# A change to a kernel

A Trainium2 kernel in raw Bass. Each change is traced through the code before it is run; then its result is given, and at the end why.

## The inputs

From the reference program:

~~~python
D_MODEL = 1024
BATCH = 1
SEQ = 1024
DEPTH = 2
GRID_W = 64
CTX_LEN = 256
EPS = 1e-6
F_GROUPS = 4
F_GDIM = 64
F_WIDTH = F_GROUPS * F_GDIM
NA_HEADS = 8
HEAD_DIM = 64
NA_WIDTH = NA_HEADS * HEAD_DIM
NA_WIN_R = 8
NA_WIN_C = 16
ATTN_SCALE = HEAD_DIM ** -0.5
ROPE_BASE = 10000.0
ROPE_HALF = HEAD_DIM // 2
ROPE_PER_AXIS = HEAD_DIM // 4
CONV_WIDTH = 256
CONV_K = 3
N_BRANCH = 3
COL_F = 0
COL_Q = COL_F + F_WIDTH
COL_K = COL_Q + NA_WIDTH
COL_V = COL_K + NA_WIDTH
COL_CX = COL_V + NA_WIDTH
COL_CB = COL_CX + CONV_WIDTH
COL_CC = COL_CB + CONV_WIDTH
COL_G = COL_CC + CONV_WIDTH
IN_WIDTH = COL_G + N_BRANCH * D_MODEL
N_EXPERTS = 16
N_GROUPS = 4
EXPERTS_PER_GROUP = N_EXPERTS // N_GROUPS
TOPK_GROUPS = 1
TOP_K = 2
D_EXPERT = 512
MOE_BLOCK = 128
kernel_name = 'hybrid_fourier_na_conv_grouped_moe_dit'
_drawn_inputs = setup_inputs
def setup_inputs(seed: int = 0) -> dict:
    key = jax.random.key(seed)
    ks = jax.random.split(key, 24)
    D = D_MODEL
    def nrm(k, shape, scale):
        return jax.random.normal(k, shape, jnp.float32) * scale
    return {
        'x': nrm(ks[0], (BATCH, SEQ, D), 1.0),
        'c': nrm(ks[1], (BATCH, D), 1.0),
        'ctx': nrm(ks[2], (BATCH, CTX_LEN, D), 1.0),
        'c_ctx': nrm(ks[3], (D,), 1.0),
        'ada_w': nrm(ks[4], (DEPTH, D, 6 * D), 0.5 * D ** -0.5),
        'ada_b': nrm(ks[5], (DEPTH, 6 * D), 0.02),
        'norm1_g': 1.0 + nrm(ks[6], (DEPTH, D), 0.05),
        'w_in': nrm(ks[7], (DEPTH, D, IN_WIDTH), D ** -0.5),
        'qn_g': 1.0 + nrm(ks[8], (DEPTH, HEAD_DIM), 0.05),
        'kn_g': 1.0 + nrm(ks[9], (DEPTH, HEAD_DIM), 0.05),
        'rpb': nrm(ks[10], (DEPTH, NA_HEADS, 2 * NA_WIN_R - 1, 2 * NA_WIN_C - 1), 0.2),
        'conv_w': nrm(ks[11], (DEPTH, CONV_K, CONV_WIDTH), CONV_K ** -0.5),
        'w_f': nrm(ks[12], (DEPTH, F_WIDTH, D), F_WIDTH ** -0.5),
        'w_na': nrm(ks[13], (DEPTH, NA_WIDTH, D), NA_WIDTH ** -0.5),
        'w_cv': nrm(ks[14], (DEPTH, CONV_WIDTH, D), CONV_WIDTH ** -0.5),
        'w_o': nrm(ks[15], (DEPTH, D, D), D ** -0.5),
        'norm2_g': 1.0 + nrm(ks[16], (DEPTH, D), 0.05),
        'router_w': nrm(ks[17], (D, N_EXPERTS), D ** -0.5),
        'router_b': nrm(ks[18], (N_EXPERTS,), 0.01),
        'w1': nrm(ks[19], (DEPTH, N_EXPERTS, D, D_EXPERT), D ** -0.5),
        'w3': nrm(ks[20], (DEPTH, N_EXPERTS, D, D_EXPERT), D ** -0.5),
        'w2': nrm(ks[21], (DEPTH, N_EXPERTS, D_EXPERT, D), D_EXPERT ** -0.5),
    }
def setup_inputs(seed=0):
    import zlib
    import numpy as np
    out = dict(_drawn_inputs(seed))
    spreads = {}
    factors = {'qn_g': 5.909, 'kn_g': 5.512, 'rpb': 6.499}
    for name, (base, spread) in spreads.items():
        noise = np.random.default_rng([zlib.crc32(name.encode()), seed]).standard_normal(out[name].shape)
        drawn = base * np.exp(spread * noise) if base else spread * noise
        out[name] = __import__('jax').numpy.asarray(drawn.astype(out[name].dtype))
    for name, factor in factors.items():
        out[name] = (out[name] * factor).astype(out[name].dtype)
    return out
~~~

## The kernel

This version passes the check below. Parts that the changes do not touch are left out, as marked.

~~~python
import concourse.bass as bass
from concourse import mybir
from contextlib import ExitStack
import numpy as np
F32 = mybir.dt.float32
F32R = mybir.dt.float32r
I32 = mybir.dt.int32
ALU = mybir.AluOpType
ACT = mybir.ActivationFunctionType
AX = mybir.AxisListType
P = 128
D = 1024
# ... lines 13 to 20 left out
NT = (SEQ + CTX) // P
# ... lines 22 to 57 left out
A_X = 0
A_H = A_X + NT * D
A_ATT = A_H + NT * D
# ... lines 61 to 68 left out
    def __init__(self, sem, base=0):
        self.sem, self.base, self.n = sem, base, 0
# ... lines 71 to 76 left out
def hybrid_backbone(nc, a, out):
    with ExitStack() as es:
        def sb(name, shape, dt=F32):
            return es.enter_context(nc.sbuf_tensor(name, shape, dt))
        wide = [es.enter_context(nc.psum_tensor(f"wide{i}", [P, 1024], F32)) for i in range(2)]
        banks = [w[:, 512 * i:512 * i + 512] for w in wide for i in range(2)]
# ... lines 83 to 89 left out
        ident = sb("ident", [P, P])
# ... lines 91 to 93 left out
        state = dict(
            nc=nc, a=a, out=out, banks=banks, wide=wide, vec=vec, mod=mod, scale1=scale1, ident=ident, eps=eps_col,
# ... lines 96 to 111 left out
        def sem(name):
            n = names["used"]
            names["used"] += 1
            assert n < STAGE_SEMS
            return stage_semaphores.enter_context(
                nc.semaphore(f"{name}_{names['stage']}", num=sets[names["stage"] % 2][n]))
# ... lines 118 to 130 left out
        def place(at, *dims, dtype=F32):
            skip = at % 8
            start, n = at - skip, int(np.prod(dims)) + skip
            assert start + n <= ARENA
            if (start, n, dtype) not in placed:
                kind = "part" if dtype == F32R else "place"
                placed[start, n, dtype] = nc.alloc_sbuf_tensor_at(f"{kind}_{start}_{n}", [P, n], dtype,
                                                                  offset=arena_base + 4 * start)
            return shaped(placed[start, n, dtype][:, skip:n], dims)
# ... lines 140 to 142 left out
        state["sem"], state["place"], state["clear_last"] = sem, place, clear_last
# ... lines 144 to 159 left out
PLAN_BEFORE = 97
# ... lines 161 to 168 left out
RT_TOTAL = RT_ROW + 1
# ... lines 170 to 173 left out
def keep_turning(s, pe, bank, count):
    for _ in range(count):
        pe.matmul(bank[:, 0:P], s["ident"][:], s["ident"][:], start=True, stop=True)
# ... lines 177 to 180 left out
def apart(eng, passed):
    eng.sem_inc(passed, 1)
class Modulations:
    CH = 12
    def __init__(self, s, first, count, weights, rows, order=None):
        self.s, self.weights, self.rows = s, weights, rows
        self.chunks = order or range(first, first + count)
        sem = s["sem"]
        self.loaded = [sem(f"ada_w_loaded_{i}") for i in range(len(weights))]
        self.product, self.copied = sem("mod_product"), sem("mod_rows_copied")
        self.turned, self.kept = sem("mod_turned"), sem("mod_kept")
# ... lines 192 to 215 left out
            dve.tensor_copy(self.rows[32 * j:32 * j + 2], self.s["banks"][6][32 * j:32 * j + 2, :])\
# ... lines 217 to 225 left out
    def keep(self, dve, i):
        layer, chunk = divmod(self.chunks[i], self.CH)
        dve.wait_ge(self.turned, i + 1)
        at = V_ADAB + layer * 48 + 4 * chunk
        dve.tensor_tensor(self.s["mod"][:, layer, 4 * chunk:4 * chunk + 4, :],
                          self.s["banks"][7][:, 0:8].rearrange("p (t w) -> p t w", w=2),
                          self.s["vec"][:, at:at + 4].unsqueeze(2).broadcast_to([P, 4, 2]), ALU.add)\
            .then_inc(self.kept, 1)
FIRST_CHUNKS = 4
CONV_CHUNKS = 2
GATE_CHUNKS = 2 * Modulations.CH - FIRST_CHUNKS - CONV_CHUNKS
# ... lines 237 to 244 left out
def arrive_and_project(s, layer, last):
    nc, sem, place, part, vec, mod, banks = (s[k] for k in ("nc", "sem", "place", "part", "vec", "mod", "banks"))
    HI, LO, U = part(A_H, NT, KD, P), part(A_X, NT, KD, P), place(A_U, NT, F_WIDTH)
    X, XN = place(A_H, NT, D), place(A_X, NT, D)
# ... lines 249 to 251 left out
    at = A_ATT
# ... lines 253 to 265 left out
    at = A_ATT + 26624
# ... lines 267 to 320 left out
    with nc.Block() as block:
        @block.sync
        def _(sp):
            s["clear_last"](sp)
            if layer == 0:
                def load_x(t):
                    rows = s["a"]["x"][0][t * P:(t + 1) * P] if t < NTX else \
                        s["a"]["ctx"][0][(t - NTX) * P:(t - NTX + 1) * P]
                    sp.dma_start(X[:, t], rows).then_inc(s_x[t], 16)
# ... lines 330 to 346 left out
            else:
# ... lines 348 to 350 left out
                for t in range(NT):
# ... lines 352 to 354 left out
                    if t == 3:
                        for q in range(NTX, NT):
                            sp.dma_start(X[:, q], s["x_rows"][q * P:(q + 1) * P]).then_inc(s_x[q], 16)
# ... lines 358 to 379 left out
        def _(pe):
# ... lines 381 to 383 left out
            def turn(t):
# ... lines 385 to 389 left out
                for h in range(2):
                    for j in range(4):
                        mm = pe.transpose(banks[4 + 2 * (t % 2) + h][:, j * P:(j + 1) * P],
                                          XN[:, t, (4 * h + j) * P:(4 * h + j + 1) * P], s["ident"][:])
# ... lines 394 to 479 left out
        def _(act):
# ... lines 481 to 489 left out
            def measure(t):
                if layer:
                    act.wait_ge(s_up, t + 1)
                    act.dma_start(s["x_rows"][t * P:(t + 1) * P], X[:, t]).then_inc(s_xst[t % 4], 16)
# ... lines 494 to 499 left out
                act.activation(to, X[:, t], ACT.Square, accum_out=sq[:, t:t + 1]).then_inc(s_x2, 1)
# ... lines 501 to 520 left out
            if layer == 0:
# ... lines 522 to 526 left out
                act.dma_start(s["ident"][:], s["a"]["consts"][:, C_ID:C_ID + P]).then_inc(s_small, 16)
# ... lines 528 to 591 left out
        def _(dve):
# ... lines 593 to 596 left out
            def update(t):
# ... lines 598 to 603 left out
                dve.tensor_tensor(X[:, t], X[:, t], XN[:, t], ALU.add).then_inc(s_up, 1)
            def scale(t):
# ... lines 606 to 610 left out
                dve.scalar_tensor_tensor(XN[:, t], X[:, t], rstd[:, t:t + 1], gain[w], ALU.mult, ALU.mult)\
                    .then_inc(s_a, 1)
            def norm(t):
# ... lines 614 to 617 left out
                dve.tensor_tensor(XN[:, t], XN[:, t], shift[w], ALU.add).then_inc(s_xn, 1)
# ... lines 619 to 627 left out
            if layer == 0:
# ... lines 629 to 651 left out
                dve.tensor_tensor(XN[:, 0], XN[:, 0], shift[0], ALU.add).then_inc(s_xn, 1)
# ... lines 653 to 684 left out
            for m, (c, t) in enumerate(second):
# ... lines 686 to 696 left out
                dve.tensor_reduce(ssum[:, b], sqb[b].rearrange("p (h d) -> p h d", d=HD), AX.X,
                                  ALU.add).then_inc(s_ss, 1)
# ... lines 699 to 716 left out
        def _(pool):
# ... lines 718 to 720 left out
            for m, (c, t) in enumerate(second):
# ... lines 722 to 733 left out
                if t < NTX:
                    rots += 2
                    pool.wait_ge(s_rot, rots)
                    pool.tensor_tensor(res[r], res[r], rot[b], ALU.add).then_inc(s_res, 1)
                else:
                    pool.sem_inc(s_res, 1)
# ... lines 740 to 750 left out
def conv_branch(s, layer, last):
    nc, sem, place, vec, banks = s["nc"], s["sem"], s["place"], s["vec"], s["banks"]
# ... lines 753 to 760 left out
    at = A_ATT + 4096 + 512
# ... lines 762 to 768 left out
    if layer == 0:
        ada = Modulations(s, FIRST_CHUNKS, CONV_CHUNKS, [place(A_ATT, KD, 512)],
# ... lines 771 to 784 left out
    with nc.Block() as block:
        @block.sync
        def _(sp):
            s["clear_last"](sp)
            if layer == 0:
                for i in range(CONV_CHUNKS):
                    ada.load(sp, i)
# ... lines 792 to 795 left out
            if layer == 0:
                sp.wait_ge(ada.product, CONV_CHUNKS)
# ... lines 798 to 801 left out
        def _(pe):
            turn = None
            for n, (j, (t0, tn, _)) in enumerate(work):
# ... lines 805 to 809 left out
                for q in range(3):
# ... lines 811 to 818 left out
                    if turn is not None:
                        ada.turn(pe, turn)
                        turn = None
                    if 3 * n + q in ada_at:
                        turn = ada_at[3 * n + q]
                        ada.multiply(pe, turn)
            if layer == 0:
                pe.wait_ge(ada.kept, CONV_CHUNKS)
# ... lines 827 to 845 left out
        def _(dve):
# ... lines 847 to 851 left out
            if layer == 0:
                ada.clear_rows(dve)
            keep = None
            done = Count(s_y)
            for n, (j, (t0, tn, off)) in enumerate(work):
                for q in range(3):
                    if q == 2:
                        dve.wait_ge(s_x, n + 1)
                        multiplied(dve, n, 2)
                        if n == NW:
                            dve.wait_ge(s_y, done.now())
                        dve.tensor_tensor(u[:, off + t0:off + t0 + tn], banks[3 * (n % 2) + 2][:, 0:tn],
                                          xc[n % 2][:, 0:tn], ALU.mult).then_inc(s_u, 1)
                    if keep is not None:
                        ada.keep(dve, keep)
                        keep = None
                    if 3 * n + q in ada_at:
                        keep = ada_at[3 * n + q]
                        ada.copy(dve, keep)
# ... lines 871 to 873 left out
                for t0, tn, off in segs:
                    w = [vec[:, V_CONV + layer * 6 + j * 3 + i:V_CONV + layer * 6 + j * 3 + i + 1] for i in range(3)]
                    yy = y[:, t0:t0 + tn]
                    if done.n:
                        dve.wait_ge(s_y, done.now())
                    done.up(dve.tensor_scalar(yy, u[:, off:off + tn], w[0], None, ALU.mult))
                    for i in (1, 2):
                        dve.wait_ge(s_y, done.now())
                        done.up(dve.scalar_tensor_tensor(yy, u[:, off + i:off + i + tn], w[i], yy,
                                                         ALU.mult, ALU.add))
                    dve.wait_ge(s_y, done.now())
                    dve.wait_ge(s_g, n + 1)
                    done.up(dve.tensor_tensor(YC[:, j, t0:t0 + tn], yy, YC[:, j, t0:t0 + tn], ALU.mult))
            if layer == 0:
                dve.wait_ge(ada.kept, CONV_CHUNKS)
            dve.wait_ge(s_y, done.now())
def fourier_branch(s, layer, last):
    nc, sem, place, banks = s["nc"], s["sem"], s["place"], s["banks"]
    U, FT = place(A_U, NT, F_WIDTH), place(A_FT, 2, TOK)
    H = SEQ // 2
    at = A_R
# ... lines 895 to 901 left out
    at = A_R + 16384
# ... lines 903 to 908 left out
    with nc.Block() as block:
# ... lines 910 to 971 left out
        def _(dve):
            for ct in range(2):
                dve.wait_ge(s_fm, ct + 1)
                dve.wait_ge(s_odd, ct + 1)
                dve.tensor_tensor(FT[:, ct, 0:H], banks[4 + 2 * ct][:, 0:H], odd[ct], ALU.add).then_inc(s_f, 1)
# ... lines 977 to 986 left out
    place = s["place"]
# ... lines 988 to 1000 left out
    to = attention_inputs(s)[2][(pair * 6 + k) % 3]
# ... lines 1002 to 1004 left out
def attention(s, layer, last):
    nc, sem, place, banks, wide, ident = s["nc"], s["sem"], s["place"], s["banks"], s["wide"], s["ident"]
    ATT = place(A_ATT, PAIRS, TOK)
    at = A_R
# ... lines 1009 to 1018 left out
    at = A_QK + 2 * TOK + 3 * BIAS_SLOT
# ... lines 1020 to 1062 left out
    with nc.Block() as block:
        @block.sync
        def _(sp):
# ... lines 1066 to 1086 left out
            sp.sem_inc(s_q, 16 * NQD)
            sp.sem_inc(s_k, 16)
            sp.sem_inc(s_bias[0], 32)
# ... lines 1090 to 1112 left out
        def _(pe):
            def turn(pair, half):
# ... lines 1115 to 1121 left out
                for bank, src, of in ((0, qs, q_tiles), (2, ks, k_tiles)):
                    for i, t in enumerate(of):
                        mm = pe.transpose(banks[bank + i // 4][:, i % 4 * P:(i % 4 + 1) * P], src[:, t], ident[:])
                    if of:
                        mm.then_inc(s_kt, 1)
                    else:
                        pe.sem_inc(s_kt, 1)
# ... lines 1129 to 1148 left out
            def turn_probs(n):
                k = KEYS // P if local(n) else CTX // P
                for h in range(2):
# ... lines 1152 to 1154 left out
                    for m in range(min(k, 4)):
                        mm = pe.transpose(banks[4 + h][:, m * P:(m + 1) * P], pr[n % 2][h][:, m * P:(m + 1) * P],
                                          ident[:])
                    mm.then_inc(s_t[h], 1)
            def turn_rest(n):
# ... lines 1160 to 1163 left out
                if k > 4:
                    for h in range(2):
                        pe.transpose(banks[6][:, h * P:(h + 1) * P], pr[n % 2][h][:, 4 * P:5 * P], ident[:])
                ri = st[n % 4][:, 6:8].unsqueeze(2).broadcast_to([P, 2, 64])
                for h in range(2):
                    mm = pe.matmul(banks[6][64 * h:64 * h + 64, 2 * P:3 * P], ri[:, h], ident[:], start=True, stop=True)
# ... lines 1170 to 1185 left out
            done, turns = 0, 0
            for step, (what, i, half) in enumerate(steps):
# ... lines 1188 to 1190 left out
                if done:
                    pe.wait_ge(s_bi, 2 * done)
# ... lines 1193 to 1200 left out
                done += 1
# ... lines 1202 to 1214 left out
        def _(dve):
# ... lines 1216 to 1221 left out
            def add_bias(n):
# ... lines 1223 to 1228 left out
                for h in range(2):
# ... lines 1230 to 1236 left out
                    dve.tensor_tensor_reduce(out=pr[n % 2][h][:, 0:w], in0=wide[h][:, 0:w], in1=to_add, scale=1.0,
                                             scalar=-3e38, op0=ALU.add, op1=ALU.max,
# ... lines 1239 to 1285 left out
        def _(act):
            def copy_queries(pair, half, turns):
# ... lines 1288 to 1290 left out
                elif last:
                    act.sem_inc(s_qc, 1)
# ... lines 1293 to 1327 left out
def load_gate_weights(s, sp, layer, chunk, q, loaded):
    at, n = q * KD + sum(BRANCH_KS[:q]), KD + BRANCH_KS[q]
    sp.dma_start(s["place"](GATE_W_AT[q], n, P), s["a"]["w_gates"][layer, bass.ds(chunk, 1), :, at:at + n]
# ... lines 1331 to 1333 left out
def gates_and_merge(s, layer, last):
    nc, sem, place, banks, part = s["nc"], s["sem"], s["place"], s["banks"], s["part"]
# ... lines 1336 to 1339 left out
    at = A_R + KD * TOK
    wb = [place(GATE_W_AT[q], KD + branches[q][1], P) for q in range(3)]
    wlo = [part(GATE_W_AT[q], KD, P) for q in range(3)]
    whi = [part(at + 4608 + q * 1024, KD, P) for q in range(3)]
    at += 4608 + 3072
    whole = 2 if last else 0
    if last:
        tail = NTX * D
        src_hi = [part(A_R + KD * SEQ, 2, SEQ), (part(A_H + tail, 2, SEQ), part(A_X + tail, 2, SEQ))]
        src_lo = [part(A_FT, 2, TOK), part(A_ATT, PAIRS, TOK)]
        bhi = [part(A_ATT, PAIRS, TOK)[:, 0:1, SEQ:TOK], part(A_ATT, PAIRS, TOK)[:, 1:3, SEQ:TOK]]
        blo = [part(GATE_W_AT[q], KD + branches[q][1], P)[:, KD:] for q in range(2)]
        s_shi, s_slo, s_bhi, s_blo = sem("branches_hi"), sem("branches_lo"), sem("branch_weights_hi"), \
            sem("branch_weights_lo")
    sg = [place(at + i * 512, 512) for i in range(2)]
    prod = [place(at + 1024 + i * 512, 512) for i in range(2)]
    spans = [(0, 512), (512, 512)] + ([] if last else [(1024, 256)])
    NS = len(spans)
    s_w = [sem(f"gate_w_loaded_{q}") for q in range(3)]
    s_whi, s_wlo = sem("weights_hi"), sem("weights_lo")
    s_gm, s_bm, s_sg, s_pr, s_mg = sem("gate_product"), sem("branch_product"), sem("gate_ready"), sem("gated"), sem("merged")
    s_pool, s_wo = sem("gpsimd_passed"), sem("w_o_loaded")
    s_zero, s_fill = sem("zeros"), sem("slots_filled")
    zeros = place(ARENA - D, D)
# ... lines 1364 to 1375 stand in the diff
        return src_hi[0][:, k] if q == 0 else src_hi[1][k // 2][:, k % 2]
    def pairs_of(x):
        return x.rearrange("p (a b) n -> p a (b n)", b=2)
    def first_ada(i, b, q):
        return i * 3 + (3 * b + q + FIRST_CHUNKS + CONV_CHUNKS)
    def ada_steps(i, b, q, n):
        return i * 48 + (48 * b + 16 * q + n + 1)
    def chunks(eng, body, between=None):
        with eng.Fori(0, KD - 3, 2) as i:
            for b in range(2):
                body(i, b, False, ada)
        if between is not None:
            between()
        for b in range(2):
            body(KD - 2, b, b == 1, False)
    with nc.Block() as block:
        @block.sync
        def _(sp):
            s["clear_last"](sp)
            sp.sem_inc(s_w[0], 16)
            sp.sem_inc(s_w[2], 16)
            load_gate_weights(s, sp, layer, 0, 1, s_w[1])
            with sp.Fori(1, KD, 1) as i:
                for q in range(3):
# ... lines 1400 to 1413 left out
        def _(pe):
            pe.sem_inc(s_bm, U)
            def body(i, b, final, modulate):
                for n, (q, span) in enumerate(work):
                    t0, tn = spans[span]
                    src, ks = branches[q]
                    if span == 0:
                        pe.wait_ge(s_w[q], i * 16 + (b * 16 + 16))
                        pe.wait_ge(s_whi, i * 3 + (b * 3 + q + 1))
                        pe.wait_ge(s_wlo, i * 3 + (b * 3 + q + 1))
                    pe.wait_ge(s_pr, i * U + (b * U + n + 1))
                    for k in range(KD):
                        mm = split_product(pe, by_tile(banks[2 * (n % 3)][:, 0:tn]), (whi[q][:, k, :], wlo[q][:, k, :]),
                                           (tiles_of(HI, k, t0, tn), tiles_of(LO, k, t0, tn)), k == 0, k == KD - 1)
                    mm.then_inc(s_gm, 1)
                    if q < whole:
                        if span == 0:
                            pe.wait_ge(s_slo, (2, 6)[q])
                            pe.wait_ge(s_blo, i * 2 + (b * 2 + q + 1))
                        for k in range(ks):
                            mm = split_product(pe, banks[2 * (n % 3) + 1][:, 0:tn],
                                               (bhi[q][:, k // 2, k % 2 * P:k % 2 * P + P], blo[q][:, k]),
                                               (high(q, k)[:, t0:t0 + tn], src_lo[q][:, k, t0:t0 + tn]),
                                               k == 0, k == ks - 1)
                    for k in range(ks if q >= whole else 0):
                        mm = pe.matmul(banks[2 * (n % 3) + 1][:, 0:tn], wb[q][:, KD + k, :], src[:, k, t0:t0 + tn],
                                       start=k == 0, stop=k == ks - 1)
# ... lines 1441 to 1454 stand in the diff
            def round_weights(i, q):
                act.wait_ge(s_w[q], i * 16 + 16)
                act.activation(whi[q], wb[q][:, 0:KD], ACT.Copy).then_inc(s_whi, 1)
                if q < whole:
                    act.activation(bhi[q], pairs_of(wb[q][:, KD:]), ACT.Copy).then_inc(s_bhi, 1)
            def load_piece(i, b, q, p):
                act.wait_ge(s_ac, ada_steps(i, b, q, max(4 * p - 4, 0)))
                act.dma_start(pieces[p % 2], ada_w[bass.ds(first_ada(i, b, q), 1), :, 2 * p:2 * p + 2]
                              .rearrange("o p k n -> p (o k) n")).then_inc(s_pl[p % 2], 16)
            def body(i, b, final, modulate):
                for n, (q, span) in enumerate(work):
                    tn, m = spans[span][1], b * U + n
                    if modulate and n == 0 and b == 0:
                        load_piece(i, b, q, 0)
                        load_piece(i, b, q, 1)
                    if span == 0 and not (final and q == 2):
                        round_weights(i + (b + (q + 1) // 3), (q + 1) % 3)
                    act.wait_ge(s_gm, i * U + (m + 1))
                    act.wait_ge(s_pr, i * U + (m + 2))
                    act.activation(sg[m % 2][:, 0:tn], banks[2 * (n % 3)][:, 0:tn], ACT.Sigmoid).then_inc(s_sg, 1)
                    if modulate and span == 0:
                        load_piece(i, b, q, 2)
                        load_piece(i, b, q, 3)
                    if modulate and span == 1 and (b, q) != (1, 2):
                        for p in range(2):
                            act.wait_ge(s_ac, ada_steps(i, b, q, 12 + 4 * p))
                            load_piece(i, b + (q + 1) // 3, (q + 1) % 3, p)
            round_weights(0, 0)
            for q in range(whole):
                for k in range(branches[q][1]):
                    act.activation(high(q, k), branches[q][0][:, k, 0:SEQ], ACT.Copy).then_inc(s_shi, 1)
            chunks(act, body)
        @block.vector
        def _(dve):
            def leave_weights(i, q):
                dve.wait_ge(s_whi, i * 3 + (q + 1))
                dve.tensor_tensor(wlo[q], wb[q][:, 0:KD], whi[q].bitcast(F32), ALU.subtract).then_inc(s_wlo, 1)
                if q < whole:
                    dve.wait_ge(s_bhi, i * 2 + (q + 1))
                    dve.tensor_tensor(pairs_of(blo[q]), pairs_of(wb[q][:, KD:]), bhi[q].bitcast(F32), ALU.subtract)\
                        .then_inc(s_blo, 1)
            def add_piece(i, b, q, p):
                dve.wait_ge(s_pl[p % 2], i * 96 + (96 * b + 32 * q + 16 * (p // 2) + 16))
                for kk in range(2):
                    for w in range(2):
                        n = 4 * p + 2 * kk + w
                        col = s["silu"][:, 2 * p + kk, w:w + 1]
                        if n >= 2:
                            dve.wait_ge(s_ac, ada_steps(i, b, q, n - 1))
                            dve.scalar_tensor_tensor(sums[:, w], pieces[p % 2][:, kk], col, sums[:, w], ALU.mult, ALU.add)\
                                .then_inc(s_ac, 1)
# ... lines 1506 to 1513 stand in the diff
                for n, (q, span) in enumerate(work):
                    (t0, tn), m = spans[span], b * U + n
                    if span == 0 and not (final and q == 2):
                        leave_weights(i + (b + (q + 1) // 3), (q + 1) % 3)
                    if modulate and span < 2:
                        add_piece(i, b, q, 2 * span)
                        add_piece(i, b, q, 2 * span + 1)
                    dve.wait_ge(s_sg, i * U + (m + 1))
                    dve.wait_ge(s_bm, i * U + (m + U + 1))
                    if q == 0:
                        to = MERGED[:, bass.ds(i + b, 1), t0:t0 + tn].rearrange("p o n -> p (o n)")
                    else:
                        c = b * 2 * NS + n - NS
                        to = prod[c % 2][:, 0:tn]
                        dve.wait_ge(s_mg, i * (2 * NS) + (c + 1))
                    dve.tensor_tensor(to, banks[2 * (n % 3) + 1][:, 0:tn], sg[m % 2][:, 0:tn], ALU.mult)\
                        .then_inc(s_pr, 1)
                    if modulate and span == 2:
                        keep_mods(i, b, q)
# ... lines 1533 to 1539 stand in the diff
                    dve.wait_ge(s_shi, 2 * q + k + 1)
                    dve.tensor_tensor(src_lo[q][:, k, 0:SEQ], branches[q][0][:, k, 0:SEQ], high(q, k).bitcast(F32),
# ... lines 1542 to 1553 stand in the diff
                    if q == 0:
                        continue
                    t0, tn = spans[span]
                    c = b * 2 * NS + n - NS
                    pool.wait_ge(s_pr, i * U + (b * U + n + 4))
                    pool.wait_ge(s_mg, i * (2 * NS) + (c + 2))
                    to = MERGED[:, bass.ds(i + b, 1), t0:t0 + tn].rearrange("p o n -> p (o n)")
                    apart(pool, s_pool)
                    pool.tensor_tensor(to, to, prod[c % 2][:, 0:tn], ALU.add).then_inc(s_mg, 1)
            pool.sem_inc(s_mg, 2)
            chunks(pool, body, clear)
            pool.wait_ge(s_mg, 2 + KD * NS * 2)
def broadcast_columns(s, pe, columns, bank):
    for j, col in enumerate(columns):
        mm = pe.matmul(bank[:, j * P:(j + 1) * P], col.broadcast_to([P, P]), s["ident"][:], start=True, stop=True)
    return mm
def mix_and_route(s, layer, last):
    nc, sem, place, vec, mod, banks, part = (s[k] for k in ("nc", "sem", "place", "vec", "mod", "banks", "part"))
    NQ = NTX if last else NT
    NW = 1 if last else 2
    MERGED, MLO, MHI = merged_rows(s, last), part(A_R, KD, SEQ if last else TOK), part(A_H, NT, KD, P)
    at = A_R + KD * TOK
    wo = [place(A_ATT, KD, 512), place(at, KD, 512)]
    wlo = [part(A_ATT, KD, 512), part(at, KD, 512)]
    whi = [part(A_ATT + 4096, KD, 512), part(at + 4096, KD, 512)]
    g1 = place(A_ATT + 8192, 2, D)
    X, H2 = [place(i * D, D) for i in range(3)], [place((3 + i) * D, D) for i in range(3)]
    mul, add = place(6 * D, 2, D), place(8 * D, 2, D)
    HT2 = [place(A_H + t * D, KD, P) for t in range(NQ)]
    junk = [place(A_H + t * D, D) for t in range(NQ)]
    at = A_R + KD * TOK + 8192
# ... lines 1585 to 1588 left out
    ones = place(at + KD * EXP + RT_TOTAL, P)
# ... lines 1590 to 1595 left out
        at, size = free[0], int(np.prod(dims))
# ... lines 1597 to 1605 left out
    nb, acc, nbr, cmp, cols, before = cell(8), cell(EXP), cell(EXP), cell(EXP), cell(8), cell(EXP)
# ... lines 1607 to 1612 left out
    s_b, s_bc, s_sh, s_mul, s_one = sem("mod_rows"), sem("mod_rows_copied"), sem("scale2"), sem("scale2_gain"), \
        sem("ones")
# ... lines 1615 to 1633 left out
    with nc.Block() as block:
        @block.sync
        def _(sp):
            s["clear_last"](sp)
            def load_x(t):
# ... lines 1639 to 1642 left out
                sp.dma_start(X[t % 3], rows).then_inc(s_xl[t % 3], 16)
# ... lines 1644 to 1654 left out
            for t in range(NQ):
# ... lines 1656 to 1665 left out
                sp.dma_start(to[t * P:(t + 1) * P], X[t % 3]).then_inc(s_xst[t % 3], 16)
# ... lines 1667 to 1683 left out
        def _(pe):
# ... lines 1685 to 1705 left out
            def turn(t):
# ... lines 1707 to 1711 left out
                for h in range(2):
                    if t == NQ - 1 and h:
                        pe.wait_ge(s_h2, NQ + 1)
                    for j in range(4):
                        mm = pe.transpose(banks[4 + h][:, j * P:(j + 1) * P],
                                          H2[t % 3][:, (4 * h + j) * P:(4 * h + j + 1) * P], s["ident"][:])
# ... lines 1718 to 1729 left out
            def rank(p):
                if p == 0:
                    pe.wait_ge(s_one, 1)
# ... lines 1733 to 1738 left out
                pe.matmul(banks[7][:, EXP:2 * EXP], ones, M[p % 2][:, 0], start=False, stop=False)
                pe.matmul(banks[7][:, 0:2 * EXP].rearrange("p (t e) -> p t e", e=EXP), ones,
# ... lines 1741 to 1769 left out
            pe.matmul(banks[6][0:EXP, 32:33], MS[(NQ // 2 - 1) % 2], ones[:, 0:1], start=True, stop=True).then_inc(s_cnt, 1)
# ... lines 1771 to 1775 left out
            for j in range(2):
                mm = pe.matmul(banks[5][0:1, j * P:(j + 1) * P], cols[:, j:j + 1], s["ident"][:], start=True, stop=True)
# ... lines 1778 to 1780 left out
        def _(act):
# ... lines 1782 to 1798 left out
            def square_half(h):
                t, cs = NQ - 1, slice(h * 512, (h + 1) * 512)
                act.wait_ge(s_x, order(t, h) + 1)
                act.activation(junk[t - 1 + h][:, cs], X[t % 3][:, cs], ACT.Square, accum_out=sqh[:, h:h + 1]).then_inc(s_sq, 1)
# ... lines 1803 to 1816 left out
            def norm(t):
                act.wait_ge(s_x, updated(t))
                act.activation(junk[t], X[t % 3], ACT.Square, accum_out=sq[:, t:t + 1]).then_inc(s_sq, 1)
# ... lines 1820 to 1822 left out
            def copy_rows(n):
                v, w, h = broadcasts[n]
                act.wait_ge(s_b, n + 1)
                act.activation((g1, mul, add)[v][:, w, h * 512:(h + 1) * 512], banks[4 + n % 4][:], ACT.Copy)\
# ... lines 1827 to 1851 left out
        def _(dve):
# ... lines 1853 to 1860 left out
            def update(t, h):
# ... lines 1862 to 1869 left out
                dve.tensor_tensor(X[t % 3][:, cs], X[t % 3][:, cs], tmp[n % 2], ALU.add).then_inc(s_x, 1)
            def norm(t):
# ... lines 1872 to 1879 left out
                for h in range(parts):
                    cs = slice(h * D // parts, (h + 1) * D // parts)
                    dve.scalar_tensor_tensor(H2[t % 3][:, cs], X[t % 3][:, cs], rstd[:, t:t + 1], mul[:, w, cs],
                                             ALU.mult, ALU.mult).then_inc(s_a, 1)
                    dve.wait_ge(s_a, t + h + 1)
                    dve.tensor_tensor(H2[t % 3][:, cs], H2[t % 3][:, cs], add[:, w, cs], ALU.add).then_inc(s_h2, 1)
            def per_tile(x, n):
                return x.unsqueeze(2).broadcast_to([P, 2, n])
            def mark_groups(p):
                Sc = S[p % 2]
                dve.wait_ge(s_sg, p + 1)
                do(dve.tensor_tensor(SB, Sc, vec[:, V_RB:V_RB + EXP].unsqueeze(1).broadcast_to([P, 2, EXP]), ALU.add))
                g = SB.rearrange("p t (g e) -> p (t g) e", e=4)
                do(dve.tensor_tensor(hi, g[:, :, 0:2], g[:, :, 2:4], ALU.max))
                do(dve.tensor_tensor(both, g[:, :, 0:2], g[:, :, 2:4], ALU.add))
                do(dve.tensor_tensor(top, hi[:, :, 0], hi[:, :, 1], ALU.add))
# ... lines 1896 to 1898 left out
                do(dve.tensor_reduce(one, top2, AX.X, ALU.max))
                do(dve.tensor_tensor(mark2, top2, per_tile(one, 4), ALU.is_equal))
                do(dve.tensor_tensor(mark2, mark2, desc[:, 0:4].unsqueeze(1).broadcast_to([P, 2, 4]), ALU.mult))
                do(dve.tensor_reduce(one, mark2, AX.X, ALU.max))
                do(dve.tensor_tensor(mark2, mark2, per_tile(one, 4), ALU.not_equal))
                do(dve.scalar_tensor_tensor(g, mark.unsqueeze(2).broadcast_to([P, 8, 4]), NEG, g, ALU.mult, ALU.add))
            def choose(p):
                to = OH[p % 2]
                for j in range(2):
                    chosen = to[:, j].rearrange("p (t e) -> p t e", e=EXP)
                    do(dve.tensor_reduce(one, SB, AX.X, ALU.max))
                    do(dve.tensor_tensor(T1, SB, per_tile(one, EXP), ALU.is_equal))
                    do(dve.tensor_tensor(T1, T1, desc.unsqueeze(1).broadcast_to([P, 2, EXP]), ALU.mult))
                    do(dve.tensor_reduce(one, T1, AX.X, ALU.max))
                    do(dve.tensor_tensor(chosen, T1, per_tile(one, EXP), ALU.is_equal))
                    if j == 0:
                        do(dve.scalar_tensor_tensor(SB, chosen, 2 * NEG, SB, ALU.mult, ALU.add))
                if p >= 2:
                    dve.wait_ge(s_pp, p - 1)
                dve.tensor_tensor(M[p % 2].rearrange("p t e -> p (t e)"), to[:, 0], to[:, 1], ALU.add).then_inc(s_m, 1)
            def weigh(p):
# ... lines 1920 to 1922 left out
                do(dve.tensor_reduce(wd.rearrange("p j t -> p (j t)"), T2.rearrange("p j (t e) -> p (j t) e", e=EXP),
                                     AX.X, ALU.add))
                do(dve.tensor_tensor(fd[:, 0], wd[:, 0], wd[:, 1], ALU.add))
# ... lines 1926 to 1932 left out
                do(dve.tensor_tensor(MS[p % 2], MS[(p + 1) % 2], M[p % 2][:, 0], ALU.add))
                dve.tensor_tensor(MS[p % 2], MS[p % 2], M[p % 2][:, 1], ALU.add).then_inc(s_ms, 1)
            def locate(p):
                dve.wait_ge(s_pp, p + 1)
                dve.tensor_tensor(SB, banks[7][:, 0:2 * EXP].rearrange("p (t e) -> p t e", e=EXP),
                                  start.unsqueeze(1).broadcast_to([P, 2, EXP]), ALU.add).then_inc(s_rk, 1)
# ... lines 1939 to 1941 left out
                do(dve.tensor_reduce(fd.rearrange("p j t -> p (j t)"), T2.rearrange("p j (t e) -> p (j t) e", e=EXP),
                                     AX.X, ALU.add))
                dve.wait_ge(s_wt, p + 1)
                dve.tensor_copy(dest[:, :, 2 * p:2 * p + 2], fd).then_inc(s_dest, 1)
            dve.tensor_scalar(sc2, mod[:, layer, CM:CM + KD, :], 1.0, None, ALU.add).then_inc(s_sh, 1)
            dve.memset(ones, 1.0).then_inc(s_one, 1)
# ... lines 1948 to 1985 left out
            dve.tensor_reduce(nb[0:EXP, 0:1], SB[0:EXP, 0, 0:NT], AX.X, ALU.add).then_inc(s_nb, 1)
# ... lines 1987 to 1990 left out
            do(dve.tensor_scalar(nbr, nbr, -1.0, float(CAP // P), ALU.mult, ALU.add))
            do(dve.tensor_scalar(cmp, acc, row, None, ALU.is_le))
            do(dve.tensor_reduce(cols[:, 2:3], cmp, AX.X, ALU.add))
            do(dve.tensor_scalar(T1[:, 0], acc, acc[:, EXP - 1:EXP], None, ALU.is_lt))
            do(dve.tensor_reduce(cols[:, 3:4], T1[:, 0], AX.X, ALU.add))
            do(dve.tensor_tensor(T1[:, 0], cmp, nbr, ALU.mult))
            do(dve.tensor_reduce(cols[:, 4:5], T1[:, 0], AX.X, ALU.add))
            do(dve.tensor_tensor(cols[:, 0:1], cols[:, 2:3], cols[:, 3:4], ALU.min))
            dve.tensor_scalar(cols[:, 1:2], cols[:, 4:5], row, float(EXP * CAP // P), ALU.add, ALU.min)\
                .then_inc(s_cols, 1)
            do(dve.tensor_scalar(before, acc, acc[:, EXP - 1:EXP], 2.0, ALU.is_equal, ALU.mult))
            do(dve.tensor_tensor(before, before, acc, ALU.add))
# ... lines 2003 to 2010 left out
        def _(pool):
# ... lines 2012 to 2016 left out
            def send(t):
                pool.wait_ge(s_dest, t // 2 + 1)
                for j in range(2):
                    pool.indirect_dma_start(
                        out=s["slot_info"], out_offset=bass.IndirectOffsetOnAxis(dest[:, j, t:t + 1], 0),
# ... lines 2022 to 2032 left out
def experts(s, layer, last):
    nc, sem, place, banks, part, vec = (s[k] for k in ("nc", "sem", "place", "banks", "part", "vec"))
    MAXB = ((SEQ if last else TOK) * 2 + EXP * (P - 1)) // P
# ... lines 2036 to 2039 left out
    at = 0
# ... lines 2041 to 2051 left out
    ident = s["ident"]
# ... lines 2053 to 2083 left out
    def block_start(eng, n):
        return eng.value_load(plan[0:1, bass.ds(n + PLAN_START, 1)], min_val=0, max_val=EXP * CAP // P) * P
    with nc.Block() as block:
        @block.sync
        def _(sp):
            s["clear_last"](sp)
            for b in range(2):
                sp.sem_inc(s_w2[b], 16)
            def load_w2(e):
                sp.dma_start(w2[:, e % 2], s["a"]["w2"][layer, e]).then_inc(s_w2[e % 2], 16)
            for e in range(EXP):
# ... lines 2095 to 2100 left out
                for i in range(PIECES):
                    if loaded_ahead(e, i):
                        sp.sem_inc(s_w13[b][i], 16)
# ... lines 2104 to 2111 left out
                if e == 1:
                    sp.sem_inc(s_w2[0], 16)
# ... lines 2114 to 2119 left out
            if not last:
                done = sp.value_load(plan[0:1, PLAN_BEFORE + EXP:PLAN_BEFORE + EXP + 1], min_val=0, max_val=MAXB + 2)
            if not last:
                for s_product in (s_h1, s_h3):
                    sp.wait_ge(s_product, done + 1)
# ... lines 2125 to 2131 left out
                sp.wait_ge(s_y, done * 2 + 2)
                sp.sem_inc(s_room, 1)
# ... lines 2134 to 2139 left out
        def _(pe):
            pe.sem_inc(s_h1, 1)
            pe.sem_inc(s_h3, 1)
            pe.sem_inc(s_y, 2)
            def turn_slots(half, b, n):
# ... lines 2145 to 2147 left out
                for j in range(4):
                    mm = pe.transpose(banks[half][:, j * P:(j + 1) * P],
                                      xb[b][:, (4 * half + j) * P:(4 * half + j + 1) * P], ident[:])
                mm.then_inc(s_tx, 1)
            def up(a, b, e, slot):
                for k in range(KD):
                    if k % PK == 0:
                        pe.wait_ge(s_split, e * PIECES + ((a * KD + k) // PK + 2 * PIECES + 1))
                    mm = split_product(pe, banks[2 + a][:], (xhi[b][:, k, :], xlo[b][:, k, :]),
                                       [w[:, bass.ds(slot, 1), a * KD + k, :].rearrange("p o n -> p (o n)")
# ... lines 2158 to 2175 left out
            def turn_gated(r, b):
                pe.wait_ge(s_g, r * 2 + (b + 2))
                pe.wait_ge(s_gc, r * 2 + (b + 1))
                for j in range(4):
                    mm = pe.transpose(banks[4][:, j * P:(j + 1) * P], gl[:, j * P:(j + 1) * P], ident[:])
                mm.then_inc(s_tg, 1)
            def down(r, b, e):
# ... lines 2183 to 2187 left out
                for h in range(2):
                    pe.wait_ge(s_yc, r * 4 + (2 * b + h + 1))
                    for k in range(4):
                        mm = pe.matmul(banks[6 + h][:], gt[:, k, :],
                                       w2[:, bass.ds(slot, 1), k, h * 512:(h + 1) * 512]
                                       .rearrange("p o n -> p (o n)"), start=k == 0, stop=k == 3)
                    mm.then_inc(s_y, 1)
            def body(r):
                experts_of = [pe.value_load(plan[0:1, bass.ds(r * 2 + (b + PLAN_EXPERT), 1)], min_val=0, max_val=EXP - 1)
# ... lines 2197 to 2210 left out
            e = pe.value_load(plan[0:1, bass.ds(R * 2 + PLAN_EXPERT, 1)], min_val=0, max_val=EXP - 1)
# ... lines 2212 to 2216 left out
            pe.sem_inc(s_h1, 2)
            pe.sem_inc(s_h3, 2)
            pe.sem_inc(s_y, 4)
# ... lines 2220 to 2229 left out
        def _(act):
            def load_tokens(to, n, loaded):
                act.dma_start(to[:], s["slot_info"][bass.ds(block_start(act, n), P)]).then_inc(loaded, 16)
# ... lines 2233 to 2236 left out
            act.sem_inc(s_sl, 1)
            act.sem_inc(s_gc, 1)
            act.sem_inc(s_3c, 1)
            act.sem_inc(s_yc, 2)
            act.sem_inc(s_xh, 4)
            act.sem_inc(s_tg, 1)
# ... lines 2243 to 2307 left out
        def _(dve):
            dve.sem_inc(s_split, 2 * PIECES)
# ... lines 2310 to 2337 left out
            if not last:
# ... lines 2339 to 2350 left out
                dve.tensor_scalar(s["scale1"][:], s["mod"][:, layer + 1, KD:2 * KD, :], 1.0, None, ALU.add)\
# ... lines 2352 to 2356 left out
        def _(pool):
            pool.sem_inc(s_g, 1)
            pool.sem_inc(s_xl, 2)
# ... lines 2360 to 2368 left out
            def gather_rows(b):
                pool.indirect_dma_start(out=xb[b], out_offset=None, in_=s["h2_rows"],
                                        in_offset=bass.IndirectOffsetOnAxis(togather[b][:, 0:1], 0))\
# ... lines 2372 to 2375 left out
            def add_rows(b):
                pool.indirect_dma_start(out=s["out"][0] if last else s["acc"],
                                        out_offset=bass.IndirectOffsetOnAxis(toadd[b][:, 0:1], 0),
                                        in_=yb[b], in_offset=None, compute_op=ALU.add).then_inc(s_add, 16)
# ... lines 2380 to 2423 left out
    s_go = s["sem"]("adds_passed")
# ... lines 2425 to 2459 left out
def _routing():
    r = np.zeros((P, RT_TOTAL), np.float32)
    r[:, RT_TRI:RT_TRI + P] = np.triu(np.ones((P, P)), 1)
# ... lines 2463 to 2466 left out
    r[0:EXP, RT_UPTO:RT_UPTO + EXP] = np.triu(np.ones((EXP, EXP)))
# ... lines 2468 to 2523 left out
    data = dict(
        x=arr("x"), ctx=arr("ctx"), vectors=vectors, consts=consts, routing=routing, info_rows=info_rows, info_empty=info_empty, trig=trig, dft=dft,
        ada_w=arr("ada_w").reshape(DEPTH, KD, P, 12, 512).transpose(0, 3, 2, 1, 4),
        w_rows=np.concatenate(rows, 2), w_conv=w_conv.reshape(DEPTH, P, 2, KD, 3 * P),
        w_gates=np.concatenate(parts, 3), bias=bias,
        w_o=arr("w_o").reshape(DEPTH, KD, P, 2, 512).transpose(0, 3, 2, 1, 4),
# ... lines 2530 to 2543 left out
~~~

## The check

Each version is built for the chip and then run in the instruction-level simulator with its race detector on. The run must end, and the outputs must be finite and agree with the reference within bounds. A version can fail by a data race, a semaphore race, a deadlock, NaN or inf, wrong values, a read of memory that it has not written, or a refusal by the build. The simulator fills memory that was never written with NaN and refuses most reads of bytes that still belong to an earlier tile.

## Change 1, to the kernel above

~~~diff
--- before.py
+++ after.py
@@ -1364,12 +1364,12 @@
     ada = layer == 0
     pieces = [place(A_R + 6 * TOK + b * D, 2, 512) for b in range(2)]
     sums = place(at + 2048, 2, 512)
-    ones = place(at + 2048 + D, 8)
+    totals = place(at + 2048 + D, 2, 4)
     ada_w = s["a"]["ada_w"].rearrange("l c p k n -> (l c) p k n")
     mods = s["mod"][:].rearrange("p l c w -> p (l c) w")
     if ada:
         s_pl = [sem(f"ada_w_loaded_{b}") for b in range(2)]
-        s_ac, s_sum, s_keep, s_one = sem("ada_sums"), sem("mod_columns"), sem("mod_kept"), sem("ones")
+        s_ac, s_sum, s_keep, s_tot = sem("ada_sums"), sem("mod_rows_turned"), sem("mod_kept"), sem("mod_columns")
     U = 3 * NS
     work = [(q, span) for q in range(3) for span in range(NS)]
     def high(q, k):
@@ -1441,14 +1441,13 @@
                     mm.then_inc(s_bm, 1)
                     if modulate and span == 2:
                         pe.wait_ge(s_ac, ada_steps(i, b, q, 16))
-                        for j in range(4):
-                            for w in range(2):
-                                mm = pe.matmul(banks[6][:, 2 * j + w:2 * j + w + 1], sums[:, w, j * P:(j + 1) * P],
-                                               ones[:, 0:1], start=True, stop=True)
+                        pe.wait_ge(s_keep, i * 3 + (b * 3 + q + 1))
+                        for w in range(2):
+                            for j in range(4):
+                                mm = pe.transpose(banks[6 + w][:, j * P:(j + 1) * P], sums[:, w, j * P:(j + 1) * P],
+                                                  s["ident"][:])
                         mm.then_inc(s_sum, 1)
             keep_turning(s, pe, banks[0], 10)
-            if ada:
-                pe.wait_ge(s_one, 1)
             chunks(pe, body)
         @block.scalar
         def _(act):
@@ -1506,8 +1505,13 @@
                         else:
                             dve.tensor_scalar(sums[:, w], pieces[p % 2][:, kk], col, None, ALU.mult).then_inc(s_ac, 1)
             def keep_mods(i, b, q):
-                dve.wait_ge(s_sum, i * 3 + (3 * b + q + 1))
-                dve.tensor_tensor(mods[:, bass.ds(first_ada(i, b, q) * 4, 4)], banks[6][:, 0:8].rearrange("p (t w) -> p t w", w=2),
+                done = i * 3 + (3 * b + q + 1)
+                dve.wait_ge(s_sum, done)
+                for w in range(2):
+                    dve.tensor_reduce(totals[:, w], banks[6 + w].rearrange("p (t n) -> p t n", n=P), AX.X, ALU.add)\
+                        .then_inc(s_tot, 1)
+                dve.wait_ge(s_tot, i * 6 + (6 * b + 2 * q + 2))
+                dve.tensor_tensor(mods[:, bass.ds(first_ada(i, b, q) * 4, 4)], totals.rearrange("p w t -> p t w"),
                                   s["vec"][:, bass.ds(first_ada(i, b, q) * 4 + V_ADAB, 4)].unsqueeze(2)
                                   .broadcast_to([P, 4, 2]), ALU.add).then_inc(s_keep, 1)
             def body(i, b, final, modulate):
@@ -1533,7 +1537,7 @@
             dve.sem_inc(s_pr, 3)
             if ada:
                 dve.sem_inc(s_ac, 1)
-                dve.memset(ones, 1.0).then_inc(s_one, 1)
+                dve.sem_inc(s_keep, 1)
             leave_weights(0, 0)
             for q in range(whole):
                 for k in range(branches[q][1]):
@@ -1542,12 +1546,12 @@
                                       ALU.subtract).then_inc(s_slo, 1)
             chunks(dve, body)
             if ada:
-                dve.wait_ge(s_keep, GATE_CHUNKS)
+                dve.wait_ge(s_keep, GATE_CHUNKS + 1)
         @block.gpsimd
         def _(pool):
             def clear():
                 if ada:
-                    pool.wait_ge(s_sum, GATE_CHUNKS)
+                    pool.wait_ge(s_keep, GATE_CHUNKS + 1)
                 pool.memset(zeros, 0.0).then_inc(s_zero, 1)
             def body(i, b, final, modulate):
                 for n, (q, span) in enumerate(work):
~~~

### Trace

1. Hunk by hunk.
   - 1364: `ones = place(at + 2048 + D, 8)` becomes `totals = place(at + 2048 + D, 2, 4)`. `s_one` goes, `s_tot` arrives, and the name string of `s_sum` changes.
   - 1441 (PE): eight N=1 matmuls into `banks[6]` become eight 128x128 transposes, into `banks[6]` (w=0) and `banks[7]` (w=1). A wait on `s_keep` is added and the wait on `s_one` is removed.
   - 1506 (DVE): `keep_mods` gains two reduces from banks 6 and 7 into `totals`, a wait on `s_tot`, and reads `totals` in the add.
   - 1533 (DVE): the memset of `ones` becomes `dve.sem_inc(s_keep, 1)`.
   - 1542: DVE's final wait on `s_keep` is 18+1. Pool's clear waits on `s_keep` at 18+1 instead of `s_sum` at 18.

2. Space and names. `totals` is 2x4 = 8 fp32 columns at the same start as `ones`, so `place` computes the same start, length and dtype key. The footprint has zero growth. The semaphore count stays: `s_one` out, `s_tot` in, both only under `if ada`. No printed line of this function reads `ones` or `s_one` any more; the old readers were the matmuls and PE's wait, both in the diff.

3. Do the transposes compute the same thing? `sums[:, w, j*P:(j+1)*P]` is [128 k, 128 n]; its transpose in bank 6+w, columns 128j to 128j+127, is [128 n, 128 k]. Reducing over the innermost 128 leaves, at partition n and column t=j, the sum over k. That is what the old matmul against a column of ones gave. `totals[:, w]` is [P, 4], and `totals.rearrange("p w t -> p t w")` gives [P, 4, 2], matching the destination and the bias broadcast to [P, 4, 2]. The values agree to fp32 rounding.

4. Operand legality. In and identity are fp32 and the output is fp32 in PSUM, 512 columns per bank, one bank per transpose. Other transposes here have this form, for example `pe.transpose(banks[half][:, j * P:(j + 1) * P], ...)`. Can a later transpose's flag damage an earlier one in its bank? The Trainium skill's PSUM page says `first_mm` clears bits, not data, and names four 128x128 transposes packed into one bank as fine since nothing accumulates. The reduce has one PSUM tensor input and an SBUF fp32 output; the add now has two SBUF inputs, both starting at partition 0. `banks[6 + w].rearrange` is called without `[:]`; whether entries 4 to 7 are slices or handles lies in left-out lines. The printed construction `w[:, ...]` makes slices for the first four, so nothing printed shows a refusal.

5. Is bank 7 free? With work index n, the gate and branch products use `banks[2 * (n % 3)]` and `+ 1`, hence 0 to 5. `keep_turning` uses `banks[0]`. ScalarE reads 0, 2, 4; DVE reads 1, 3, 5. Banks 6 and 7 belong to this path alone in the printed code of this function.

6. Trip counts. `Fori(0, KD - 3, 2)` with KD=8 gives i = 0, 2, 4; two b and three q make 18 = GATE_CHUNKS (24-4-2). The tail bodies pass `modulate=False`. With g = i*3+3b+q, g runs 0 to 17. NS=3 in layer 0, so `span == 2` exists.

7. PE's wait `s_keep >= i*3 + (b*3 + q + 1)` is g+1. For g=0 it needs 1, which `dve.sem_inc(s_keep, 1)` supplies. For g=8 (i=2, b=0, q=2) it needs 9: the seed plus keeps 0 to 7. For g=17 it needs 18: the seed plus keeps 0 to 16. Can another increment meet wait 1? Keep 0 needs `s_sum >= 1`, which comes only after PE passed that wait, so the seed alone meets it. All increments come from DVE.

8. Are banks 6 and 7 overwritten while being reduced? Keep g-1 was issued only after `s_tot >= 2(g-1)+2`, so both reduces of g-1 had completed. PE's wait for that keep therefore places its new writes after the old reads. No collision and no data race there.

9. `s_sum`: `mm` after the two loops is the transpose w=1, j=3. Is one increment enough for eight? The Trainium skill's TensorE page states matmuls complete in program order, and a transpose is a matmul in transpose mode. DVE waits `g+1`, so both banks are complete.

10. `s_tot`: two increments per chunk, wait i*6+(6b+2q+2) = 2g+2. g=0: 2; g=8: 12+4+2=18; g=17: 24+6+4+2=36. Every needed value takes both reduces. This wait covers the same-engine read-after-write on `totals`, which DVE order alone would not make safe.

11. Can reduces of chunk g+1 overwrite `totals` while keep g still reads it? They sit behind `s_sum >= g+2`, reached after PE saw `s_keep >= g+2`, which includes keep g's completion. That chain orders it.

12. `sums` reuse: chunk g+1's first `tensor_scalar` into `sums` follows keep g on DVE, whose `s_sum` wait shows the transposes have read. PE's `s_ac` wait, 16g+17 with the seed of 1, is unchanged and covers both halves. The first chunk needs no more.

13. Deadlock question: PE at chunk g, span 2, now waits for keep g-1. That keep needs `s_sum` of g-1, issued earlier by PE, plus DVE's multiply of the same n, which needs `s_sg` and `s_bm` from products PE had issued before. The seed breaks the first step. DVE's add of chunk g's pieces needs its own earlier steps and the pieces, whose loads on ScalarE wait for `s_ac` and stand behind ScalarE's waits on `s_gm` and `s_pr` for earlier products and multiplies. No cycle.

14. Pool. `clear` runs after the loop, waits for 19 = 1+18, and memsets `zeros` at ARENA-D. If that overlaps `totals`, the last keep's read is complete at 19; `s_sum` would not have shown that. The last keep depends on no pool instruction after `clear`, so the wait ends. DVE's closing wait is 19 too.

15. Removed waits: `s_one` guarded only `ones`. The identity is a separate tensor, already read by `keep_turning`. Layer 1 has `ada` false, so it creates none of these semaphores and runs no keep.

16. Weighing: no fault follows from the printed lines. The riskiest new access is the transposes into banks 6 and 7 across chunks, closed by `pe.wait_ge(s_keep, i * 3 + (b * 3 + q + 1))`. What remains is the bare `.rearrange` on a bank and left-out lines of the sync queue. The forecast is a pass.

Verdict before the run: it passes the check (chance of passing: 88 in 100).

### Result

The version passed the check. It also gave the right result on a Trainium2 chip.

## Why change 1 passed

A near version read memory that it had not written, or went out of bounds:

~~~text
RuntimeError: Attempt to read data for sbuf tensor place_51712_8_6113 (id: 125) accessed memory that's potentially conflicting with
  - place_50880_1024_6110 (line 137, 
~~~

From that version to this one:

~~~diff
--- before.py
+++ after.py
@@ -1552,5 +1552,5 @@
             def clear():
                 if ada:
-                    pool.wait_ge(s_sum, GATE_CHUNKS)
+                    pool.wait_ge(s_keep, GATE_CHUNKS + 1)
                 pool.memset(zeros, 0.0).then_inc(s_zero, 1)
             def body(i, b, final, modulate):
~~~

The riskiest spot is `totals`, placed inside the region Pool later zeroes. The message gives its start and length as 51712 and 8. The other buffer, 50880 and 1024, matches `zeros = place(ARENA - D, D)` with D = 1024, so it covers 50880 to 51903 and contains all of `totals` (51712 to 51719).

The near version let Pool memset `zeros` once `s_sum` reached 18. `s_sum` is incremented by PE's last transpose, so it shows only that `sums` has been read. DVE still has the last chunk's two reduces into `totals` and the add that reads it. Pool could therefore zero those bytes first, and the read of `place_51712_8` conflicted with the 1024-wide buffer, as the message says.

`pool.wait_ge(s_keep, GATE_CHUNKS + 1)` prevents this. `s_keep` starts at 1 and gains one per completed add, so 19 means that the eighteenth add has read `totals`. The old kernel could wait on `s_sum` because `ones`, at that same start, was read only by PE matmuls before the counted increment.

The rule comes from the code: Pool's memset must follow the last DVE reader. The message confirms the overlap.

The trace in hindsight. The forecast was right. Step 14 decided it: it sets the wait at 19, and says that `s_sum` would not have shown the last read of `totals`. It left the overlap conditional ("If that overlaps `totals`"); the message settles it as 51712 to 51719 inside 50880 to 51903. The closing step instead named the transposes into banks 6 and 7 as the riskiest access. Step 4 left open whether `banks[6 + w].rearrange` is accepted, which rested on left-out lines; the pass settles that it builds. Step 5 spoke for printed code only, and the check and the chip run show no conflict there.

To carry over. When a sum moves from the tensor engine to a scratch buffer read by the vector engine, check that any later clear of overlapping arena bytes waits on the vector engine's last read, not on the old matmul count.
